# A change to a kernel

A Trainium2 kernel in Tile. Each change is traced through the code before it is run; then its result is given, and at the end why.

## The inputs

From the reference program:

~~~python
D_MODEL = 1024
BATCH = 1
SEQ = 512
DEPTH = 1
DEC_BATCH = 8
DEC_SEQ = 8
PAST_LEN = 4096
PAGE_SIZE = 128
MIX_WIDTH = 2 * D_MODEL
SSD_WIDTH = MIX_WIDTH // 2
RWKV_WIDTH = MIX_WIDTH - SSD_WIDTH
SSD_HEAD_DIM = 64
SSD_HEADS = SSD_WIDTH // SSD_HEAD_DIM
SSD_GROUPS = 2
SSD_HPG = SSD_HEADS // SSD_GROUPS
SSD_STATE = 128
SSD_CONV = 4
SSD_CHUNK = 128
SSD_CONV_DIM = SSD_WIDTH + 2 * SSD_GROUPS * SSD_STATE
RWKV_HEAD_DIM = 64
RWKV_HEADS = RWKV_WIDTH // RWKV_HEAD_DIM
DECAY_LORA = 64
AAA_LORA = 64
GATE_LORA = 128
RWKV_PROJ = 3 * RWKV_WIDTH + DECAY_LORA + AAA_LORA + GATE_LORA
IN_PROJ = SSD_WIDTH + SSD_CONV_DIM + SSD_HEADS + RWKV_PROJ
IN_SPLITS = (SSD_WIDTH, SSD_WIDTH + SSD_CONV_DIM, SSD_WIDTH + SSD_CONV_DIM + SSD_HEADS)
XBC_SPLITS = (SSD_WIDTH, SSD_WIDTH + SSD_GROUPS * SSD_STATE)
RWKV_SPLITS = (RWKV_WIDTH, 2 * RWKV_WIDTH, 3 * RWKV_WIDTH, 3 * RWKV_WIDTH + DECAY_LORA,
               3 * RWKV_WIDTH + DECAY_LORA + AAA_LORA)
PLE_DIM = 256
~~~

## The kernel

This version passes the check below. Parts that the changes do not touch are left out, as marked.

~~~python
import math
from contextlib import ExitStack
import concourse.bass as bass
import concourse.tile as tile
from concourse import mybir
from concourse.masks import make_identity
F32 = mybir.dt.float32
F32R = mybir.dt.float32r
AF = mybir.ActivationFunctionType
ALU = mybir.AluOpType
AX = mybir.AxisListType
PSUM = bass.MemoryType.PSUM
DRAM = bass.MemoryType.DRAM
P = 128
D = 1024
NT = 576
ND = 64
HALF = 288
KT = D // P
NFF = 22
C_DECAY = math.exp(-0.5)
EPS = 1e-6
GN_EPS = 64e-5
PV = {}
_at = 0
for _name, _n in (
    ("norm_mix", 8), ("shift_mu", 26), ("w0", 8), ("a0", 8), ("k_k", 8), ("k_a", 8), ("r_k", 8),
    ("ln_x_w", 8), ("ln_x_b", 8), ("conv_w", 48), ("conv_b", 12), ("d_skip", 8), ("ssd_norm", 8),
    ("norm_ffn", 8), ("norm_ple", 8), ("norm_final", 8),
# ... lines 30 to 32 left out
PV_COLS = _at
NSLOT = 10
SLOT = 603
RW_LORA, RW_GATE = 24, 25
G0AT = 5
NHELD = 1
PLE = 0
ZF = (2, 2, 1, 1)
FILL = (5, 4, 4, 4)
FP = ((1, 0, 1, 0, 1, 0, 0, 0), (1, 0, 1, 0, 1, 0, 0, 0), (1, 0, 1, 0, 1, 0, 0, 0), (1, 0, 0, 0, 1, 0, 0, 3))
def in_tiles(q):
    return [8 + 2 * q, 9 + 2 * q, 2 * q, 2 * q + 1, 16 + 2 * q, 17 + 2 * q]
CONV_BC = [8, 9, 10, 11]
CONV_X = [0, 1, 2, 3, 4, 5, 6, 7]
def projections():
    rest = [("xbc", c) for c in CONV_BC] + [("dt", 0)] + [("xbc", c) for c in CONV_X] + [("z", c) for c in range(8)]
    out = []
    for q in range(4):
        out += [(q, c) for c in in_tiles(q)]
        out += rest[:FILL[q]]
        rest = rest[FILL[q]:]
    return out + rest
def hybrid_step(ctx, tc, A):
    nc = tc.nc
    V, S, G, T = nc.vector, nc.scalar, nc.gpsimd, nc.tensor
    dbg = A.get("dbg")
    mark = A.get("mark", lambda s: None)
    cp = ctx.enter_context(tc.tile_pool(name="cp", bufs=1))
    wp = ctx.enter_context(tc.tile_pool(name="wp", bufs=2))
    xp = ctx.enter_context(tc.tile_pool(name="xp", bufs=8))
    lin = ctx.enter_context(tc.tile_pool(name="lin", bufs=2, space=PSUM))
    dp = ctx.enter_context(tc.tile_pool(name="dp", bufs=1, space=DRAM))
    uid = [0]
    def nm(s):
        uid[0] += 1
        return f"{s}_{uid[0]}"
    def act(out, in_, func=AF.Copy, scale=1.0, bias=0.0):
        S.activation(out, in_, func, bias=bias, scale=scale)
    lins, turn = [lin], [0]
    def lin_bank():
        turn[0] += 1
        return lins[turn[0] // 2 % len(lins)].tile([P, 1024], F32, tag="lin", name=nm("lin"))
    def lin_ps(off=224):
        return lin_bank()[:, off:off + NT]
    def bank(pool, tag, bufs):
        return pool.tile([P, 512], F32, tag=tag, name=nm(tag), bufs=bufs)
    HV = ((0, HALF), (HALF, NT))
    WIN = ((0, 0, 128), (1, 128, 128), (2, 256, 128), (3, 384, 128), (4, 448, 128))
    def const(name, shape, dt=F32):
        return cp.tile(shape, dt, tag=name, name=name)
# ... lines 83 to 88 left out
    V.tensor_scalar(nega[:], nega[:], -1.0, None, ALU.mult)
    def par(name, i=0):
        at, _ = PV[name]
        return pv[:, at + i:at + i + 1]
# ... lines 93 to 106 left out
    def keep(out, pattern, base, cm, op=ALU.is_ge):
        G.affine_select(out=out, in_=out, pattern=pattern, compare_op=op, fill=0.0, base=base,
                        channel_multiplier=cm)
# ... lines 110 to 126 left out
    at, _ = PV["w0"]
    V.tensor_scalar(hw[:, 0:16], pv[:, at:at + 16], 0.5, None, ALU.mult)
    at, _ = PV["conv_w"]
    V.tensor_scalar(hw[:, 16:76], pv[:, at:at + 60], 0.5, None, ALU.mult)
    omu = const("omu", [P, 26])
    at, n = PV["shift_mu"]
    V.tensor_scalar(omu[:], pv[:, at:at + n], -1.0, 1.0, ALU.mult, ALU.add)
    hka = const("hka", [P, 16])
    at, n = PV["k_a"]
# ... lines 136 to 139 left out
    def split(src, pool, tags, shape, lo_eng=None, hi=None, lo=None, **kw):
        hi = hi if hi is not None else pool.tile(shape, F32R, tag=tags[0], name=nm(tags[0]), **kw)
        lo = lo if lo is not None else pool.tile(shape, F32R, tag=tags[1], name=nm(tags[1]), **kw)
        act(hi[:], src)
        flip[0] += 1
        eng = lo_eng or (G if flip[0] % 2 else V)
        eng.tensor_tensor(lo[:], src, hi[:].bitcast(F32), ALU.subtract)
        return hi, lo
    def wsplit(src, n, hi=None, lo=None):
        raw = wp.tile([P, 512], F32, tag="raw", name=nm("raw"), bufs=3)
        nc.sync.dma_start(raw[:, 0:n], src)
        if hi is None:
            hi = wp.tile([P, 512], F32R, tag="whi", name=nm("whi"))
            lo = wp.tile([P, 512], F32R, tag="wlo", name=nm("wlo"))
        act(hi[:, 0:n], raw[:, 0:n])
        flip[0] += 1
        eng = G if flip[0] % 2 else V
        eng.tensor_tensor(lo[:, 0:n], raw[:, 0:n], hi[:, 0:n].bitcast(F32), ALU.subtract)
        return hi, lo
    ahead = []
    def wload(nk, hi=None, lo=None):
        if ahead:
            return ahead.pop(0)
        n = nk * P
        src = A["wts"][wat[0]:wat[0] + P * n].rearrange("(p n) -> p n", p=P)
        wat[0] += P * n
        return wsplit(src, n, hi, lo)
    def mm3(ps, whi, wlo, xhi, xlo, first, last, halves=None):
        for a, b in halves or HV:
            T.matmul(ps[:, a:b], whi, xhi[:, a:b], start=first, stop=False)
            T.matmul(ps[:, a:b], whi, xlo[:, a:b], start=False, stop=False)
            T.matmul(ps[:, a:b], wlo, xhi[:, a:b], start=False, stop=last)
    def linear(xs, ps):
        nk = len(xs)
        for k in range(0, nk, 4):
            b = min(4, nk - k)
            hi, lo = wload(b)
            for i in range(b):
                xh, xl = xs[k + i]
                mm3(ps, hi[:, i * P:(i + 1) * P], lo[:, i * P:(i + 1) * P], xh, xl, k + i == 0, k + i == nk - 1)
    def fsum(ps, w, x):
        for a, b in HV:
            T.matmul(ps[:, a:b], w, x[:, a:b], start=True, stop=True)
    mix = ExitStack()
    sp = mix.enter_context(tc.tile_pool(name="sp", bufs=1, side="right"))
    s2_ = ExitStack()
    s2 = s2_.enter_context(tc.tile_pool(name="s2", bufs=1, side="right"))
    early_ = ExitStack()
    se = early_.enter_context(tc.tile_pool(name="se", bufs=1))
    sq_ = mix.enter_context(tc.tile_pool(name="sq", bufs=1, space=PSUM))
    rmask = se.tile([P, NT], mybir.dt.bfloat16, tag="rmask", name="rmask")
# ... lines 191 to 193 left out
    sst = se.tile([P, 26, 9], F32, tag="sst", name="sst")
    nc.sync.dma_start(sst[:], A["s_shift"])
    sho = se.tile([P, 26, 9], F32, tag="sho", name="sho")
    def cx_ps():
        return bank(sq_, "cx", 2)
    def tr_ps():
        return bank(sq_, "tr", 1)
    def cb_ps():
        return bank(sq_, "cb", 1)
    def slot(name, shape=None, dt=F32):
        return se.tile(shape or [P, NT], dt, tag="s", name=nm(name), bufs=NSLOT)
    def cslot(name, shape=None, dt=F32):
        return sp.tile(shape or [P, NT], dt, tag="cv", name=nm(name), bufs=3)
    def dram(name, n, shape=(P, NT)):
        return [dp.tile(list(shape), F32, tag=f"{name}{j}", name=f"{name}_d{j}") for j in range(n)]
    gate_d, yr_d, pp_d, bv_d = dram("gate", 8), dram("yr", 8), dram("pp", 8), dram("bv", 8)
    xbc_d, sz_d = dram("xbc", 12), dram("sz", 8)
    dt_d = dp.tile([16, NT], F32, tag="dt", name="dt_d")
    mark('norm')
    xr = []
    for k in range(KT):
        x = slot("x")
        nc.sync.dma_start(x[:], A["xT"][k])
        xr.append(x)
        if k == 1:
            w0 = wload(4)
    ahead.append(w0)
    xu = [(se, sp)[i].tile([P, KT, NT], F32R, tag=f"G{i}", name=nm("xu")) for i in range(2)]
    XU, accs = [], [None, None]
    for k in range(KT):
        hi, lo = xu[0][:, k], xu[1][:, k]
        act(hi, xr[k][:], AF.Identity, scale=par("norm_mix", k))
        V.scalar_tensor_tensor(lo, xr[k][:], par("norm_mix", k), hi.bitcast(F32), ALU.mult, ALU.subtract)
        XU.append((hi, lo))
    for k in range(KT):
        sq = (se, sp)[k % 2].tile([P, NT], F32, tag=f"bk{k % 2}", name=nm("sq"), bufs=2)
        act(sq[:], xr[k][:], AF.Square)
        if accs[k % 2] is not None:
            (G, V)[k % 2].tensor_tensor(sq[:], sq[:], accs[k % 2][:], ALU.add)
        accs[k % 2] = sq
    V.tensor_tensor(accs[0][:], accs[0][:], accs[1][:], ALU.add)
    r0 = sp.tile([P, NT], F32, tag="gt", name=nm("rstd"), bufs=2)
    def rstd_by_token(acc, scale, a=0, b=NT, banks=None):
        t = None if banks else lin_bank()
        n = (b - a) // P
        ws = [(a + i * P, 0) for i in range(n)] + [(b - P, 64)] * ((b - a) % P // 64)
        st = banks[1][:, 96:96 + len(ws)] if banks else t[:, 600:600 + len(ws)]
        for i, (c, _) in enumerate(ws):
            T.matmul(st[:, i:i + 1], acc[:, c:c + P], ones[:, 0:1], start=True, stop=True)
        rn = cp.tile([P, 5], F32, tag="rn5", name=nm("rn5"), bufs=2)
        act(rn[:, 0:len(ws)], st, AF.Sqrt, scale=scale, bias=eps_t[:, 0:1])
        V.reciprocal(rn[:, 0:len(ws)], rn[:, 0:len(ws)])
        for i, (c, p) in enumerate(ws):
            o = c + p - a
            o = banks[o // 512][:, o % 512:o % 512 + P - p] if banks else t[:, o:o + P - p]
            T.matmul(o, rn[p:P, i:i + 1].to_broadcast([P - p, P]), ident[p:P, p:P],
                     start=True, stop=True)
        return None if banks else t[:, 0:b - a]
    def inv_rms():
        act(r0[:], rstd_by_token(accs[0], 1.0 / D))
    X = []
    def norm_x(n):
        for k in range(len(X), len(X) + n):
            V.scalar_tensor_tensor(xr[k][:], xr[k][:], par("norm_mix", k), r0[:], ALU.mult, ALU.mult)
            X.append(split(xr[k][:], xp, ("xhi", "xlo"), [P, NT]))
    def shifted(c, early=False, odd=False):
        ps = lin_ps()
        if early:
            linear(XU, ps)
            if early is not True:
                early()
            u = se.tile([P, NT], F32, tag="ar", name=nm("u"), bufs=2)
            V.tensor_tensor(u[:], ps, r0[:], ALU.mult)
            ps = u[:]
        else:
            linear(X, ps)
        t = sp.tile([P, NT], F32, tag="vo", name=nm("rw"), bufs=2) if odd else slot("rw")
        act(t[:], ps, AF.Identity, scale=omu[:, c:c + 1])
        mu = par("shift_mu", c)
        V.scalar_tensor_tensor(t[:, 0:65:8], sst[:, c, :], mu, t[:, 0:65:8], ALU.mult, ALU.add)
        V.scalar_tensor_tensor(t[:, ND + 1:NT], ps[:, ND:NT - 1], mu, t[:, ND + 1:NT], ALU.mult, ALU.add)
        t8, p8 = (a[:, 0:ND].rearrange("p (b t) -> p b t", b=8) for a in (t, ps))
        V.scalar_tensor_tensor(t8[:, :, 1:8], p8[:, :, 0:7], mu, t8[:, :, 1:8], ALU.mult, ALU.add)
        act(sho[:, c, 0:8], ps[:, 7:64:8])
        act(sho[:, c, 8:9], ps[:, NT - 1:NT])
        return t
    def conved(c):
        ps = lin_ps()
        linear(X, ps)
        cst = se.tile([P, 27], F32, tag="cst", name=nm("cst"), bufs=2)
        nc.sync.dma_start(cst[:], A["s_conv"][:, c, :])
        cso = se.tile([P, 27], F32, tag="cso", name=nm("cso"), bufs=2)
        E = cslot("E", [P, SLOT])
# ... lines 287 to 306 left out
    def zed(c):
        ps = lin_ps()
        linear(X, ps)
        h = cslot("hz")
        act(h[:], ps, AF.Copy, scale=0.5)
        th = cslot("thz")
        act(th[:], ps, AF.Tanh, scale=0.5)
        V.scalar_tensor_tensor(h[:], th[:], 1.0, h[:], ALU.add, ALU.mult)
        nc.sync.dma_start(sz_d[c][:], h[:])
    def dts():
        hi, lo = wsplit(A["wdt"], P)
        ps = lin_ps()[0:16]
# ... lines 319 to 326 left out
        V.scalar_tensor_tensor(x[:], x[:], 0.0, e[:], ALU.max, ALU.add)
        nc.sync.dma_start(dt_d[:], x[:])
    mark('lora')
    ul = shifted(RW_LORA, inv_rms)
    act(ul[0:64, :], ul[0:64, :], AF.Tanh)
    UL = split(ul[:], se, ("ulh", "ull"), [P, NT], bufs=1)
    def gate_in():
        ug = shifted(RW_GATE, True)
        act(ug[:], ug[:], AF.Tanh, scale=0.5)
        V.tensor_scalar(ug[:], ug[:], 0.5, 0.5, ALU.mult, ALU.add)
        return split(ug[:], sp, ("vo", "vo"), [P, NT], bufs=2)
    def gates(ugh):
        for h in range(2):
            gh, gl = wsplit(A["wg2"][:, h * 512:h * 512 + 512], 512)
            for jj in range(4):
                ps = lin_ps()
                mm3(ps, gh[:, jj * P:(jj + 1) * P], gl[:, jj * P:(jj + 1) * P], ugh[0], ugh[1], True, True)
                g = slot("g")
                act(g[:], ps)
                nc.sync.dma_start(gate_d[h * 4 + jj][:], g[:])
# ... lines 347 to 350 left out
    H = (slice(0, 64), slice(64, 128))
    jj2 = (0, 1)
    inverses = []
    for i in range(2):
        TT = (se, sp)[i].tile([P, 9, 2, 64], F32, tag=f"TT{i}", name=f"TT{i}")
        G.memset(TT[:], 0.0)
        inverses.append(TT)
    g9 = lambda t: t.rearrange("p (g t) -> p g t", g=9)
    class Quarter:
        pass
    todo = projections()
    Q = [Quarter() for _ in range(4)]
    for q, s in enumerate(Q):
        s.q, s.t = q, []
    def fill(n=1):
        for _ in range(min(n, len(todo))):
            which, c = todo.pop(0)
            mark(f'in{which}')
            if which == "xbc":
                conved(c)
            elif which == "z":
                zed(c)
            elif which == "dt":
                dts()
            else:
                Q[which].t.append(shifted(c, which == 0, which % 2 and len(Q[which].t) > 3))
    def fill_at(s, i):
        fill(FP[s.q][i])
    def fill_for(s):
        while len(s.t) < 6:
            fill()
        s.k, s.r, s.v = s.t[0:2], s.t[2:4], s.t[4:6]
    def token_sums(st, jj, sq):
        for w, a, n in WIN:
            T.matmul(st[:, w * 4 + jj * 2:w * 4 + jj * 2 + 2], sq[:, a:a + n], blk[:, 0:P:64], start=True, stop=True)
    def inv_norm(st, tag, scale, eps):
        rn = sp.tile([P, 20], F32, tag=tag, name=nm(tag), bufs=2)
        if eps:
            act(rn[:], st[:, 0:20], AF.Sqrt, scale=scale, bias=eps_t[:, 1:2])
        else:
            act(rn[:], st[:, 0:20], AF.Sqrt)
            V.tensor_scalar(rn[:], rn[:], 1e-12, None, ALU.max)
        V.reciprocal(rn[:], rn[:])
        return rn
    def by_channel(rn, jj, psum, tag):
        rnv = rn[:].rearrange("p (w h) -> p w h", w=5)[:, :, jj * 2:jj * 2 + 2].unsqueeze(3)
        if tag:
            rx = sp.tile([P, 5, 2, 64], F32, tag=tag, name=nm(tag), bufs=1)
            V.tensor_copy(rx[:], rnv.to_broadcast([P, 5, 2, 64]))
            rx4 = rx[:, 4]
        else:
            rx = slot("rx", [P, 4, 2, 64])
            V.tensor_copy(rx[:], rnv[:, 0:4].to_broadcast([P, 4, 2, 64]))
            rx4 = s2.tile([P, 2, 64], F32, tag="rx4", name=nm("rx4"))
            V.tensor_copy(rx4[:], rnv[:, 4].to_broadcast([P, 2, 64]))
        ps = psum()
        for w, a, n in WIN[:4]:
            T.matmul(ps[:, a:a + n], rx[:, w].rearrange("p a b -> p (a b)"), ident[:], start=True, stop=True)
        yield 0, 512, ps[:, 0:512]
        ps = psum()
        T.matmul(ps[:, 0:64], rx4[64:128].rearrange("p a b -> p (a b)"), ident[64:128, 64:128], start=True, stop=True)
        yield 512, NT, ps[:, 0:64]
    def prep(s):
        q = s.q
        mark(f'prep{q}')
        mid = q in (1, 2)
        s.AR = (se if mid else sp).tile([P, 2, 9, 64], F32, tag="ar" if mid else "arz", name=nm("ar"), bufs=1 + mid)
        s.G = (se, sp)[q % 2].tile([P, 9, 4, 128], F32, tag=f"G{q % 2}", name=nm("G"))
        s.PC = sp.tile([P, 2, 16], F32, tag="pc", name=nm("pc"), bufs=2)
        s.BK = []
        wl = wsplit(A["wl2"][:, q * 256:q * 256 + 256], 256)
        def lora(rows, jj, bias):
            ps = lin_ps()
            r = slice(rows * 64, rows * 64 + 64)
            c = slice(jj * P, jj * P + P)
            mm3(ps, wl[0][r, c], wl[1][r, c], UL[0][r, :], UL[1][r, :], True, True)
            t = slot("lo")
            act(t[:], ps, AF.Tanh, scale=0.5, bias=bias)
            return t
        st = cb_ps()
        for jj in jj2:
            j = 2 * q + jj
            sq = slot("sqk")
            act(sq[:], s.k[jj][:], AF.Square, scale=par("k_k", j))
            token_sums(st, jj, sq)
        fill_at(s, 0)
        mark(f'prep{q}')
        rn = inv_norm(st, "rn", 1.0, 0.0)
        for jj in jj2:
            j = 2 * q + jj
# ... lines 441 to 449 left out
            act(ip[:], ip[:], AF.Exp, scale=C_DECAY)
            V.tensor_tensor(s.AR[:, jj], g9(r[:]), g9(pb[:, 1:NT + 1]), ALU.mult)
            for e in range(2):
                act(s.G[H[e], :, 2 * jj + e, 64:128], s.AR[H[e], jj])
            G.tensor_copy(s.PC[:, jj, 0:8], pb[:, 8:65:8])
            G.tensor_copy(s.PC[:, jj, 8:16], pb[:, 128:NT + 1:64])
            G.memset(pb[:, 0:65:8], 1.0)
            G.memset(pb[:, 128:NT:64], 1.0)
            kk = slot("kk")
            for a0, b0, ps in by_channel(rn, jj, cb_ps, ""):
                V.scalar_tensor_tensor(kk[:, a0:b0], k[:, a0:b0], par("k_k", j), ps, ALU.mult, ALU.mult)
            bk = (se, sp)[q % 2].tile([P, 9, 2, 64], F32, tag=f"bk{q % 2}", name=nm("bk"), bufs=2)
            V.tensor_tensor(pb[:, 0:NT], kk[:], pb[:, 0:NT], ALU.mult)
            for e in range(2):
                act(s.G[H[e], :, 2 * jj + e, 0:64], g9(pb[H[e], 0:NT]))
# ... lines 465 to 467 left out
            for e in range(2):
                h = H[e]
                V.scalar_tensor_tensor(bk[h, :, e, :], g9(kk[h, :]), 0.5, g9(ip[h, :]), ALU.mult, ALU.mult)
                G.tensor_tensor(bk[h, :, 1 - e, :], g9(a[h, :]), g9(ip[h, :]), ALU.mult)
            V.scalar_tensor_tensor(r[:], r[:], par("r_k", j), a[:], ALU.mult, ALU.mult)
            fill_at(s, 2 + 2 * jj)
            mark(f'prep{q}')
# ... lines 475 to 478 left out
            nc.sync.dma_start(bv_d[j][:], t[:])
            s.BK.append(bk)
    def gram(s):
        mark(f'gram{s.q}')
        s.Lst = s2.tile([P, 9, 2, 64], F32, tag="Lst", name=nm("Lst"))
        for gs in ((0,), (1, 2), (3, 4), (5, 6), (7, 8)):
# ... lines 485 to 487 left out
            ps = lin.tile([P, 1024], F32, tag="lin", name=nm("lin"))
# ... lines 489 to 494 left out
            for e in range(2):
                pv5 = ps[:, e * 512:e * 512 + n * 256].rearrange("p (g h a t) -> p g h a t", g=n, h=2, a=2)
                V.tensor_tensor(s.Lst[H[e], gl], pv5[H[e], :, :, 0, :],
                                mk[H[e], 0].unsqueeze(1).unsqueeze(1).to_broadcast([64, n, 2, 64]), ALU.mult)
                act(s.G[H[1 - e], gl, e:4:2, 0:64], pv5[H[1 - e], :, :, 0, :])
                act(s.G[:, gl, e:4:2, 64:128], pv5[:, :, :, 1, :])
            for jj in jj2:
                G.tensor_tensor(s.G[:, gl, 2 * jj:2 * jj + 2, 64:128], s.G[:, gl, 2 * jj:2 * jj + 2, 64:128],
                                mk[:, 1].unsqueeze(1).unsqueeze(1).to_broadcast([P, n, 2, 64]), ALU.mult)
            for e in range(2):
                x = H[1 - e]
# ... lines 506 to 513 left out
    def decayed(s):
        for jj in jj2:
            t = s.BK[jj][:, 1:9].rearrange("p g a t -> p g (a t)")
            G.tensor_tensor(t, t, s.PC[:, jj, 8:16].unsqueeze(2).to_broadcast([P, 8, P]), ALU.mult)
    def solve(s):
        q = s.q
        mark(f'solve{q}')
        Ld = dp.tile([2, 2, 18, 32, 32], F32, tag=f"Ld{q}", name=f"Ld{q}")
        s.Td = dp.tile([2, 2, 18, 32, 32], F32, tag=f"Td{q}", name=f"Td{q}")
        s.Ad = dp.tile([2, 18, 32, 32], F32, tag=f"Ad{q}", name=f"Ad{q}")
        NB = 72
# ... lines 525 to 529 left out
        L = sp.tile([NB, 32, 32], F32, tag="L", name=nm("L"))
        nc.sync.dma_start(L[:], Ld[:].rearrange("z e g s t -> (z e g) s t"))
        Tt = s2.tile([NB, 32, 32], F32, tag="Tt", name=nm("Tt"))
# ... lines 533 to 535 left out
        tmp = s2.tile([NB, 256], F32, tag="tmp", name=nm("tmp"))
# ... lines 537 to 545 left out
    def combine(s):
        mark(f'comb{s.q}')
        TT = s.TT = inverses[s.q % 2]
        AA = s2.tile([P, 9, 2, 32], F32, tag="AA", name=nm("AA"))
# ... lines 550 to 584 left out
    def load_states(s):
        t = sp.tile([P, 8, 2, 64], F32, tag="L", name=nm("S0"))
        nc.sync.dma_start(t[:], A["s_wkv"][s.q])
        return t
    def start_states(s):
        S0 = load_states(s)
        Zp = cb_ps()
        Zv = Zp[:, 0:256].rearrange("p (j a t) -> p j a t", j=2, a=2)
        for jj in jj2:
            for e in range(2):
                ar = s.G[H[e], 0, 2 * jj + e, :].rearrange("p (a t) -> p a t", a=2)
                for b in range(8):
                    T.matmul(Zv[H[e], jj, :, b * 8:b * 8 + 8], S0[H[e], b, jj, :], ar[:, :, b * 8:b * 8 + 8],
                             start=True, stop=True)
        s.Z = sp.tile([P, 2, 2, 64], F32, tag="Z", name=nm("Z"))
        act(s.Z[:], Zv)
    def chain(s):
        TT = s.TT
        q, AR, Gt, BK, vv, PC = s.q, s.AR, s.G, s.BK, s.v, s.PC
        mark(f'chain{q}')
        SUV = [None] * 9
        def suv(g):
            if SUV[g] is None:
                SUV[g] = sp.tile([P, 2, 2, 2, 64], F32, tag="suv", name=nm("suv"), bufs=3)
            return SUV[g]
        def vput(g, e, ps):
            h = H[1 - e]
            src = ps[h].rearrange("p (j c) -> p j c", j=2)[:, :, e * 64:e * 64 + 64]
            act(suv(g)[h, :, e, :, :], src.unsqueeze(2).to_broadcast([64, 2, 2, 64]))
        def vwin(w):
            ps = tr_ps()
            for jj in jj2:
                T.transpose(ps[:, jj * P:(jj + 1) * P], vv[jj][:, w * 64:w * 64 + 128], ident[:])
            return ps[:, 0:256]
        bkt = {}
        def bktok(g):
            ps = tr_ps()
            for jj in jj2:
                T.transpose(ps[:, jj * P:(jj + 1) * P], BK[jj][:, g].rearrange("p a t -> p (a t)"), ident[:])
            t = sp.tile([P, 2, P], F32, tag="bkt", name=nm("bkt"), bufs=2)
            act(t[:].rearrange("p a c -> p (a c)"), ps[:, 0:256])
            bkt[g] = t
        def core(g):
# ... lines 628 to 633 left out
            xs = sp.tile([P, 2, 64], F32, tag="xs", name=nm("xs"), bufs=2)
            act(xs[:], xw[:, 0:2, :])
            ups = cx_ps()
            uw = ups[:].rearrange("p (j v) -> p j v", j=8)
            for jj in jj2:
                for e in range(2):
                    T.matmul(uw[H[e], jj, :], TT[H[e], g, jj, :], xs[H[e], jj, :], start=True, stop=True)
            act(sv[H[0], :, 0, 1, :], uw[H[0], 0:2, :], scale=-1.0)
            V.tensor_scalar(sv[H[1], :, 1, 1, :], uw[H[1], 0:2, :], -1.0, None, ALU.mult)
        def outp(g):
            sv = suv(g)
            ops = cx_ps()
            ow = ops[:].rearrange("p (j t) -> p j t", j=8)
            for jj in jj2:
                for e in range(2):
                    rho = s.Z[H[e], jj, 1, :] if g == 0 else AR[H[e], jj, g]
                    T.matmul(ow[H[e], jj, :], sv[H[e], jj, e, 0, :], rho, start=True, stop=False)
                    T.matmul(ow[H[e], jj, :], sv[:, jj, e, 1, :], Gt[:, g, 2 * jj + e, 64:128], start=False, stop=True)
            act(AR[:, :, g], ow[:, 0:2, :])
        def prompt_state(g):
            sv = suv(g)
            dps = cx_ps()
            dw = dps[:].rearrange("p (j v) -> p j v", j=8)
            for jj in jj2:
                for e in range(2):
                    T.matmul(dw[H[e], jj, :], bkt[g][:, jj, e * 64:e * 64 + 64], sv[:, jj, e, 1, :],
                             start=True, stop=True)
            so = None
            if g == 8:
                so = sp.tile([P, 2, 64], F32, tag="xs", name=nm("so"), bufs=2)
            for jj in jj2:
                for e in range(2):
                    h = H[e]
                    dst = so[h, jj] if g == 8 else suv(g + 1)[h, jj, e, 0, :]
                    V.scalar_tensor_tensor(dst, sv[h, jj, e, 0, :], PC[h, jj, 7 + g:8 + g], dw[h, jj, :],
                                           ALU.mult, ALU.add)
            if g == 8:
                nc.sync.dma_start(A["o_wkv_p"][q], so[:])
        def sampled():
            S0 = load_states(s)
            bktok(0)
            core(0)
            sv = suv(0)
            for jj in jj2:
                dps = cx_ps()
                for e in range(2):
                    um = sp.tile([P, 8, 64], F32, tag="gt", name=nm("um"), bufs=2)
                    G.tensor_tensor(um[:], sv[:, jj, e, 1, :].unsqueeze(1).to_broadcast([P, 8, 64]),
                                    dmb[:].unsqueeze(2).to_broadcast([P, 8, 64]), ALU.mult)
                    T.matmul(dps[H[e], :], bkt[0][:, jj, e * 64:e * 64 + 64], um[:].rearrange("p b v -> p (b v)"),
                             start=True, stop=True)
                V.tensor_tensor(S0[:, :, jj, :], dps[:].rearrange("p (b v) -> p b v", b=8), S0[:, :, jj, :], ALU.add)
                G.tensor_tensor(S0[:, :, jj, :], S0[:, :, jj, :], PC[:, jj, 0:8].unsqueeze(2).to_broadcast([P, 8, 64]),
                                ALU.mult)
            nc.sync.dma_start(A["o_wkv_s"][q], S0[:])
            outp(0)
        edge = tr_ps()
        for jj in jj2:
            T.matmul(edge[H[1], jj * P:jj * P + 64], vv[jj][H[0], 0:64], ident[H[0], 0:64], start=True, stop=True)
            T.matmul(edge[H[0], jj * P + 64:jj * P + 128], vv[jj][H[1], 512:576], ident[H[1], 64:128],
                     start=True, stop=True)
        vlast = sp.tile([64, 2, 64], F32, tag="vl", name=nm("vl"))
# ... lines 696 to 702 left out
        for e in range(2):
            G.tensor_copy(suv(0)[H[e], :, e, 0, :], ident[H[e], H[e]].unsqueeze(1).to_broadcast([64, 2, 64]))
        for g in range(1, 9):
            if g < 8:
# ... lines 707 to 709 left out
            else:
                act(suv(8)[0:64, :, 1, :, :], vlast[:].unsqueeze(2).to_broadcast([64, 2, 2, 64]))
            bktok(g)
            core(g)
# ... lines 714 to 716 left out
                sampled()
    YR = []
    def gate_bonus(j):
        if j < 6:
            gt, y = (sp.tile([P, NT], F32, tag="gt", name=nm(n), bufs=2)[:] for n in ("gt", "bvl"))
        else:
            t = sp.tile([P, 2, NT], F32, tag="bk1", name=nm("gb"), bufs=2)
            gt, y = t[:, 0], t[:, 1]
        nc.sync.dma_start(gt, gate_d[j][:])
        nc.sync.dma_start(y, bv_d[j][:])
        return gt, y
    def head_norm(s, ahead=()):
        q = s.q
        mark(f'gn{q}')
        st = tr_ps()[:, 0:20]
        Oc = []
        for jj in jj2:
            o = s.AR[:, jj].rearrange("p g t -> p (g t)")
            sq = sp.tile([P, NT], F32, tag="gt", name=nm("gsq"), bufs=2)
            for a, b in HV:
                pp = cx_ps()
                T.matmul(pp[:, 0:HALF], cen[:], o[:, a:b], start=True, stop=True)
                V.tensor_copy(o[:, a:b], pp[:, 0:HALF])
                act(sq[:, a:b], pp[:, 0:HALF], AF.Square)
            token_sums(st, jj, sq)
            Oc.append(o)
        rn = inv_norm(st, "gnr", 1.0 / 64, GN_EPS)
        for jj in jj2:
            j = 2 * q + jj
            o = Oc[jj]
            gt, y = ahead.pop(0) if ahead else gate_bonus(j)
            for a, b, ps in by_channel(rn, jj, cx_ps, "rxg"):
                V.scalar_tensor_tensor(o[:, a:b], o[:, a:b], par("ln_x_w", j), ps, ALU.mult, ALU.mult)
            (V if q == 3 else G).tensor_tensor(y, y, o, ALU.add)
            V.scalar_tensor_tensor(y, y, par("ln_x_b", j), gt, ALU.add, ALU.mult)
            if q < 3:
                nc.sync.dma_start(yr_d[j][:], y)
            else:
                YR.append(split(y, xp, ("xhi", "xlo"), [P, NT], lo_eng=G))
            if dbg:
                nc.sync.dma_start(A["d_yr"][j], y)
    def inverse(s):
        solve(s)
        fill_at(s, 7)
        combine(s)
    for s in Q:
# ... lines 763 to 770 left out
        if s.q < 3:
            inverse(s)
            chain(s)
            head_norm(s)
    while todo and todo[0][0] != "z":
        fill()
    nc.sync.dma_start(A["o_shift"], sho[:])
    early_.close()
    mix2 = ExitStack()
    me = mix2.enter_context(tc.tile_pool(name="me", bufs=1, reuse_waits="tile"))
    EARLY = ("r16", "bc", "xs", "tk", "Bt", "CBm", "CBd", "k4", "al", "dr", "DEC", "idr", "cmask")
    late = []
    def mt(name, shape, tag=None, bufs=1, dt=F32):
        tag = tag or name
        return (me if tag in EARLY else late[0] if tag == "xe" else late[1]).tile(shape, dt, tag=tag, name=nm(name), bufs=bufs)
    def r_ps():
        return bank(late[2], "r", 1)
    def y_ps():
        return bank(late[2], "y", 1)
    def d_ps():
        return bank(late[2], "d", 2)
    SW = ((0, 64), (64, 128), (192, 128), (320, 128), (448, 128))
    n4 = [0]
    def k4(name, shape, dt=F32):
        n4[0] += 1
        soon = (n4[0] - 1) % 9 < 5
        return mt(name, shape, tag="k4" if soon else "k4z", bufs=5 if soon else 4, dt=dt)
    def ple_proj():
        mark('ple_proj')
        PT = []
        for k in range(2):
            t = cslot("pt") if PLE == 0 else mt("yl", [P, NT], bufs=2)
            nc.sync.dma_start(t[:], A["pT"][k])
            PT.append(split(t[:], xp, ("xhi", "xlo"), [P, NT]))
        for c2 in range(4):
            hi, lo = wload(4)
            for i in range(2):
                c = 2 * c2 + i
                ps = lin_ps()
                for k in range(2):
                    o = (2 * i + k) * P
                    mm3(ps, hi[:, o:o + P], lo[:, o:o + P], PT[k][0], PT[k][1], k == 0, k == 1)
                t = cslot("pp") if PLE == 0 else mt("yl", [P, NT], bufs=2)
                act(t[:], ps)
                nc.sync.dma_start(pp_d[c][:], t[:])
    h16 = lambda t: t.rearrange("p (h v) -> p h v", v=64)
    def ssd():
# ... lines 818 to 830 left out
        BT, CT = BC[0:2], BC[2:4]
# ... lines 832 to 856 left out
        ps = big[:, 0:512]
# ... lines 858 to 867 left out
        ps = big[:, 512:1024]
        T.matmul(ps[:, 0:192], ones[0:16, :], dr[:].rearrange("p a b -> p (a b)"), start=True, stop=True)
        DEC = mt("DEC", [P, 12, 16])
# ... lines 871 to 932 left out
        def sampled_start():
            mark('ssddec')
            for h2 in range(2):
                R = d_ps()
# ... lines 937 to 957 left out
        def sampled(b):
            mark('ssddec')
            hd = mt("hd", [P, D], bufs=2)
            nc.sync.dma_start(hd[:], A["s_ssm"][b])
            yo = d_ps()
            for h in range(16):
                T.matmul(yo[(h % 2) * 64:(h % 2) * 64 + 64, (h // 2) * 8:(h // 2) * 8 + 8],
                         hd[:, h * 64:h * 64 + 64], cd[:, h, b * 8:b * 8 + 8], start=True, stop=True)
            bm = mt("bm", [64, 256], bufs=2)
            V.tensor_scalar(bm[:], Bt[0:64, 0, :], dmb[0:64, b:b + 1], None, ALU.mult)
            V.tensor_tensor(yoff[:, :, b * 8:b * 8 + 8], yoff[:, :, b * 8:b * 8 + 8],
                            yo[:, 0:64].rearrange("p (j t) -> p j t", j=8), ALU.add)
            for g in range(2):
                c = slice(g * 512, g * 512 + 512)
                G.tensor_tensor(h16(hd[:, c]), h16(hd[:, c]),
                                DEC[:, 4 + b, g * 8:g * 8 + 8].unsqueeze(2).to_broadcast([P, 8, 64]), ALU.mult)
                ps = d_ps()
                T.matmul(ps[:], bm[:, g * P:g * P + P], xed[0:64, c], start=True, stop=True)
                V.tensor_tensor(hd[:, c], hd[:, c], ps[:], ALU.add)
            nc.sync.dma_start(A["o_ssm_s"][b], hd[:])
        def prompt(j):
# ... lines 979 to 981 left out
            for e in range(2):
                h = 2 * j + e
                R = r_ps()
# ... lines 985 to 1002 left out
        def gated(g):
# ... lines 1004 to 1023 left out
            for i in range(4):
# ... lines 1025 to 1029 left out
                split(xs[j][:], None, (None, None), None, lo_eng=(V, G)[i % 2], hi=y2[:, 0], lo=y2[:, 1])
                YS.append((y2[:, 0], y2[:, 1]))
        sampled_start()
        for j in range(8):
# ... lines 1034 to 1041 left out
    YS = []
    steps = ssd()
    next(steps)
    inverse(Q[3])
    s2_.close()
    late.append(mix2.enter_context(tc.tile_pool(name="mf", bufs=1, reuse_waits="tile")))
    next(steps)
# ... lines 1049 to 1052 left out
    fill(99)
    if PLE == 0:
        ple_proj()
    def y_part(j, t):
        nc.sync.dma_start(t[:], yr_d[j][:])
        YR.append(split(t[:], xp, ("xhi", "xlo"), [P, NT], lo_eng=G))
    mark('yr')
    for j in range(6):
        y_part(j, cslot("yl"))
    mark('woutR')
    held = []
    for c in range(NHELD):
        ps = lin_ps()
        ws = []
        for k in range(8):
            if k % 4 == 0:
                hi, lo = wload(4)
            w = [t[:, k % 4 * P:k % 4 * P + P] for t in (hi, lo)]
            if k < 6:
                mm3(ps, *w, *YR[k], k == 0, False)
            else:
                ws.append(w)
        held.append((ps, ws))
    with tc.high_priority():
        head_norm(Q[3], [gate_bonus(6), gate_bonus(7)])
    mix.close()
    hp = ctx.enter_context(tc.tile_pool(name="hp", bufs=8, side="right", reuse_waits="tile"))
    late.append(mix2.enter_context(tc.tile_pool(name="mz", bufs=1, side="right", reuse_waits="tile")))
    late.append(mix2.enter_context(tc.tile_pool(name="ps2", bufs=1, space=PSUM, reuse_waits="tile")))
    hs = []
    def residual(c, ps):
        mark('woutR')
        h = hp.tile([P, NT], F32, tag="h", name=nm("h"))
        xl = mt("yl", [P, NT], bufs=2)
        nc.sync.dma_start(xl[:], A["xT"][c])
        V.tensor_tensor(h[:], ps, xl[:], ALU.add)
        hs.append(h)
    mark('woutR')
    for c, (ps, ws) in enumerate(held):
# ... lines 1092 to 1095 left out
        pass
    for c in range(NHELD, 8):
        mark('woutR')
        if c == PLE:
            ple_proj()
            mark('woutR')
        ps = lin_ps()
        linear(YR, ps)
        residual(c, ps)
    if PLE == 8:
        ple_proj()
    def after(c, h, gname, pool, tag, bufs, state):
        t = pool.tile([P, NT], F32, tag=tag, name=nm("hg"), bufs=bufs)
        V.tensor_scalar(t[:], h[:], par(gname, c), None, ALU.mult)
        state["x"].append(split(t[:], xp, ("xhi", "xlo"), [P, NT]))
        sq = pool.tile([P, NT], F32, tag=tag, name=nm("hsq"), bufs=bufs)
        act(sq[:], h[:], AF.Square)
        if c:
            (V if c == 7 else G).tensor_tensor(sq[:], sq[:], state["acc"][:], ALU.add)
        state["acc"] = sq
    def rstd_of(state):
        r = hp.tile([P, NT], F32, tag="rstd", name=nm("rstd"), bufs=1)
        act(r[:], rstd_by_token(state["acc"], 1.0 / D))
        return r
    mark('woutS')
    st = {"x": []}
    for c in range(8):
        ps = lin_ps()
        linear(YS, ps)
        V.tensor_tensor(hs[c][:], ps, hs[c][:], ALU.add)
        after(c, hs[c], "norm_ffn", me, "xs", 8, st)
    if dbg:
        for c in range(8):
            nc.sync.dma_start(A["d_h1"][c], hs[c][:])
    rs = rstd_of(st)
    mix2.close()
    mark('ffn')
    fp = ctx.enter_context(tc.tile_pool(name="fp", bufs=1, reuse_waits="tile"))
    lins.append(ctx.enter_context(tc.tile_pool(name="lin2", bufs=2, space=PSUM, reuse_waits="tile")))
    def ft(name, bufs=9):
        return fp.tile([P, NT], F32, tag="f", name=nm(name), bufs=bufs)
    XF = st["x"]
    AF2 = []
    for f in range(NFF):
        ps = lin_ps()
        linear(XF, ps)
        s_ = ft("sg")
        V.tensor_tensor(s_[:], ps, rs[:], ALU.mult)
        act(s_[:], s_[:], AF.Silu)
        ps = lin_ps()
        linear(XF, ps)
        V.tensor_tensor(s_[:], ps, s_[:], ALU.mult)
        AF2.append(split(s_[:], fp, (f"ah{f}", f"al{f}"), [P, NT], lo_eng=G))
    st = {"x": []}
    for c in range(8):
        ps = lin_ps()
        linear(AF2, ps)
        t = ft("dn")
        V.tensor_tensor(t[:], ps, rs[:], ALU.mult)
        G.tensor_tensor(hs[c][:], hs[c][:], t[:], ALU.add)
        after(c, hs[c], "norm_ple", fp, "f", 9, st)
    rs = rstd_of(st)
    mark('ple')
    XF = st["x"]
    WP, PL = [], []
    for c in range(8):
        pl = fp.tile([P, NT], F32, tag=f"a{'hl'[c // 6]}{16 + c % 6}", name=nm("pl"))
        nc.sync.dma_start(pl[:], pp_d[c][:])
        PL.append(pl)
    for a, b in ((0, 320), (320, NT)):
        n = b - a
        acc = None
        for c in range(8):
            if a == 0:
                WP.append([wload(4, *(fp.tile([P, 512], F32R, tag=f"a{p}{2 * c + i}", name=nm("wp")) for p in "hl"))
                           for i in range(2)])
            ps = lin_bank()[:, 0:n]
            for k in range(KT):
                hi, lo = (w[:, k % 4 * P:k % 4 * P + P] for w in WP[c][k // 4])
                xh, xl = (x[:, a:b] for x in XF[k])
                T.matmul(ps, hi, xh, start=k == 0, stop=False)
                T.matmul(ps, hi, xl, start=False, stop=False)
                T.matmul(ps, lo, xh, start=False, stop=k == KT - 1)
            t = ft("pg")[:, 0:n]
            sq = ft("sq")[:, 0:n]
            h = hs[c][:, a:b]
            V.tensor_tensor(t, ps, rs[:, a:b], ALU.mult)
            act(t, t, AF.Sigmoid)
            V.tensor_tensor(t, t, PL[c][:, a:b], ALU.mult)
            V.tensor_tensor(h, h, t, ALU.add)
            if c < 7:
                act(sq, h, AF.Square)
            else:
                V.tensor_tensor(sq, h, h, ALU.mult)
            if c:
                (V if c == 7 else G).tensor_tensor(sq, sq, acc, ALU.add)
            acc = sq
        ps = rstd_by_token(acc, 1.0 / D, 0, n)
        rl = ft("rs")[:, 0:n]
        act(rl, ps)
        for c in range(8):
            h = hs[c][:, a:b]
            if c in (2, 5):
                act(h, h, AF.Copy, scale=par("norm_final", c))
                G.tensor_tensor(h, h, rl, ALU.mult)
            else:
# ... lines 1202 to 1207 left out
    def cm(a, n=None):
        return np.ascontiguousarray(a.reshape(-1, P, *a.shape[1:]).swapaxes(0, 1))
# ... lines 1210 to 1241 left out
    def put(w, ks, cs):
        k = len(ks)
        b = w.reshape(-1, P, w.shape[1])[ks, :, cs * P:cs * P + P]
        blocks.append(np.ascontiguousarray(b.swapaxes(0, 1)).reshape(-1))
    def put_tile(w, k0, nk, c):
        k = 0
        while k < nk:
            b = min(4, nk - k)
            put(w, list(range(k0 + k, k0 + k + b)), c)
            k += b
# ... lines 1252 to 1273 left out
SHAPES = {
# ... lines 1275 to 1277 left out
NAMES = ("xT", "pT", "pv", "sm16", "s_shift", "s_conv", "s_ssm", "s_wkv", "wl2", "wg2", "wdt", "wts")
def kernel(**inputs):
# ... lines 1280 to 1284 left out
    A = {}
    for name in NAMES:
        a = arrays[name]
        A[name] = nc.dram_tensor(name, a.shape, mybir.dt.from_np(a.dtype), kind="ExternalInput").ap()
    for name, shape in SHAPES.items():
        A[name] = nc.dram_tensor(name, shape, F32, kind="ExternalOutput").ap()
# ... lines 1291 to 1297 left out
    sp = r["o_ssm_p"].reshape(P, 16, 64).transpose(1, 2, 0)
# ... lines 1299 to 1310 left out
~~~

## The check

Each version is built for the chip and then run in the instruction-level simulator with its race detector on. The run must end, and the outputs must be finite and agree with the reference within bounds. A version can fail by a data race, a semaphore race, a deadlock, NaN or inf, wrong values, a read of memory that it has not written, or a refusal by the build. The simulator fills memory that was never written with NaN and refuses most reads of bytes that still belong to an earlier tile. Tile gives a tile its slot at its first write; tiles of one tag take their slots in the order in which the code first writes them, while other ready work may be reordered; a deadlock over slots is found when the kernel is built. The race detector takes semaphore waits and drains, with what follows from them, as order. Queue order serves between TensorE's matmuls and transposes, except in the row-tile case below; on another engine it does not order a compute instruction's write after an earlier compute instruction's read, whatever the distance. It also counts as data races, when nothing orders them, two engines on one PSUM bank and 32-partition quadrant, reads included; two matmuls from different row tiles of one tiling mode into one bank and quadrant; and two Pool instructions in which different Q7 cores both read or both write the same 16 partitions, the cores being counted from each operand's start partition. A wait on an engine's compute instruction covers its earlier compute instructions. Most reads of SBUF or PSUM bytes last written under another tensor's name are refused, padding included.

## Change 1, to the kernel above

~~~diff
--- before.py
+++ after.py
@@ -37,6 +37,7 @@
 G0AT = 5
 NHELD = 1
 PLE = 0
+SQP = (1, 4)
 ZF = (2, 2, 1, 1)
 FILL = (5, 4, 4, 4)
 FP = ((1, 0, 1, 0, 1, 0, 0, 0), (1, 0, 1, 0, 1, 0, 0, 0), (1, 0, 1, 0, 1, 0, 0, 0), (1, 0, 0, 0, 1, 0, 0, 3))
@@ -180,6 +181,9 @@
     def fsum(ps, w, x):
         for a, b in HV:
             T.matmul(ps[:, a:b], w, x[:, a:b], start=True, stop=True)
+    hp = ctx.enter_context(tc.tile_pool(name="hp", bufs=1, side="right"))
+    def pair(name, shape=None):
+        return hp.tile(shape or [P, 2, NT], F32, tag="h", name=nm(name), bufs=4)
     mix = ExitStack()
     sp = mix.enter_context(tc.tile_pool(name="sp", bufs=1, side="right"))
     s2_ = ExitStack()
@@ -211,28 +215,34 @@
     dt_d = dp.tile([16, NT], F32, tag="dt", name="dt_d")
     mark('norm')
     xr = []
+    early_w = [wload(4)]
     for k in range(KT):
         x = slot("x")
         nc.sync.dma_start(x[:], A["xT"][k])
         xr.append(x)
-        if k == 1:
-            w0 = wload(4)
-    ahead.append(w0)
+        if k == 3:
+            early_w.append(wload(4))
+    ahead += early_w
     xu = [(se, sp)[i].tile([P, KT, NT], F32R, tag=f"G{i}", name=nm("xu")) for i in range(2)]
-    XU, accs = [], [None, None]
+    XU = []
     for k in range(KT):
         hi, lo = xu[0][:, k], xu[1][:, k]
         act(hi, xr[k][:], AF.Identity, scale=par("norm_mix", k))
         V.scalar_tensor_tensor(lo, xr[k][:], par("norm_mix", k), hi.bitcast(F32), ALU.mult, ALU.subtract)
         XU.append((hi, lo))
+    accs = {}
     for k in range(KT):
-        sq = (se, sp)[k % 2].tile([P, NT], F32, tag=f"bk{k % 2}", name=nm("sq"), bufs=2)
-        act(sq[:], xr[k][:], AF.Square)
-        if accs[k % 2] is not None:
-            (G, V)[k % 2].tensor_tensor(sq[:], sq[:], accs[k % 2][:], ALU.add)
-        accs[k % 2] = sq
-    V.tensor_tensor(accs[0][:], accs[0][:], accs[1][:], ALU.add)
-    r0 = sp.tile([P, NT], F32, tag="gt", name=nm("rstd"), bufs=2)
+        sq = pair("sq", [P, NT]) if k % 2 else se.tile([P, NT], F32, tag="bk0", name=nm("sq"), bufs=2)
+        e = G if k in SQP else V
+        if e is G:
+            G.tensor_tensor(sq[:], xr[k][:], xr[k][:], ALU.mult)
+        else:
+            act(sq[:], xr[k][:], AF.Square)
+        if e in accs:
+            e.tensor_tensor(sq[:], sq[:], accs[e][:], ALU.add)
+        accs[e] = sq
+    V.tensor_tensor(accs[V][:], accs[V][:], accs[G][:], ALU.add)
+    r0 = pair("rstd", [P, NT])
     def rstd_by_token(acc, scale, a=0, b=NT, banks=None):
         t = None if banks else lin_bank()
         n = (b - a) // P
@@ -249,8 +259,10 @@
             T.matmul(o, rn[p:P, i:i + 1].to_broadcast([P - p, P]), ident[p:P, p:P],
                      start=True, stop=True)
         return None if banks else t[:, 0:b - a]
-    def inv_rms():
-        act(r0[:], rstd_by_token(accs[0], 1.0 / D))
+    banks = cx_ps(), cx_ps()
+    rstd_by_token(accs[V], 1.0 / D, banks=banks)
+    act(r0[:, 0:512], banks[0][:])
+    act(r0[:, 512:NT], banks[1][:, 0:64])
     X = []
     def norm_x(n):
         for k in range(len(X), len(X) + n):
@@ -260,8 +272,6 @@
         ps = lin_ps()
         if early:
             linear(XU, ps)
-            if early is not True:
-                early()
             u = se.tile([P, NT], F32, tag="ar", name=nm("u"), bufs=2)
             V.tensor_tensor(u[:], ps, r0[:], ALU.mult)
             ps = u[:]
@@ -327,7 +337,7 @@
         V.scalar_tensor_tensor(x[:], x[:], 0.0, e[:], ALU.max, ALU.add)
         nc.sync.dma_start(dt_d[:], x[:])
     mark('lora')
-    ul = shifted(RW_LORA, inv_rms)
+    ul = shifted(RW_LORA, True)
     act(ul[0:64, :], ul[0:64, :], AF.Tanh)
     UL = split(ul[:], se, ("ulh", "ull"), [P, NT], bufs=1)
     def gate_in():
@@ -384,7 +394,7 @@
         for w, a, n in WIN:
             T.matmul(st[:, w * 4 + jj * 2:w * 4 + jj * 2 + 2], sq[:, a:a + n], blk[:, 0:P:64], start=True, stop=True)
     def inv_norm(st, tag, scale, eps):
-        rn = sp.tile([P, 20], F32, tag=tag, name=nm(tag), bufs=2)
+        rn = hp.tile([P, 20], F32, tag=tag, name=nm(tag), bufs=2)
         if eps:
             act(rn[:], st[:, 0:20], AF.Sqrt, scale=scale, bias=eps_t[:, 1:2])
         else:
@@ -395,7 +405,7 @@
     def by_channel(rn, jj, psum, tag):
         rnv = rn[:].rearrange("p (w h) -> p w h", w=5)[:, :, jj * 2:jj * 2 + 2].unsqueeze(3)
         if tag:
-            rx = sp.tile([P, 5, 2, 64], F32, tag=tag, name=nm(tag), bufs=1)
+            rx = hp.tile([P, 5, 2, 64], F32, tag="rstd", name=nm(tag), bufs=1)
             V.tensor_copy(rx[:], rnv.to_broadcast([P, 5, 2, 64]))
             rx4 = rx[:, 4]
         else:
@@ -414,7 +424,8 @@
         q = s.q
         mark(f'prep{q}')
         mid = q in (1, 2)
-        s.AR = (se if mid else sp).tile([P, 2, 9, 64], F32, tag="ar" if mid else "arz", name=nm("ar"), bufs=1 + mid)
+        shape = [P, 2, 9, 64]
+        s.AR = se.tile(shape, F32, tag="ar", name=nm("ar"), bufs=2) if mid else pair("ar", shape)
         s.G = (se, sp)[q % 2].tile([P, 9, 4, 128], F32, tag=f"G{q % 2}", name=nm("G"))
         s.PC = sp.tile([P, 2, 16], F32, tag="pc", name=nm("pc"), bufs=2)
         s.BK = []
@@ -458,7 +469,8 @@
             kk = slot("kk")
             for a0, b0, ps in by_channel(rn, jj, cb_ps, ""):
                 V.scalar_tensor_tensor(kk[:, a0:b0], k[:, a0:b0], par("k_k", j), ps, ALU.mult, ALU.mult)
-            bk = (se, sp)[q % 2].tile([P, 9, 2, 64], F32, tag=f"bk{q % 2}", name=nm("bk"), bufs=2)
+            shape = [P, 9, 2, 64]
+            bk = pair("bk", shape) if q % 2 else se.tile(shape, F32, tag="bk0", name=nm("bk"), bufs=2)
             V.tensor_tensor(pb[:, 0:NT], kk[:], pb[:, 0:NT], ALU.mult)
             for e in range(2):
                 act(s.G[H[e], :, 2 * jj + e, 0:64], g9(pb[H[e], 0:NT]))
@@ -676,11 +688,12 @@
             sv = suv(0)
             for jj in jj2:
                 dps = cx_ps()
+                ums = pair("um", [P, 2, 8, 64])
                 for e in range(2):
-                    um = sp.tile([P, 8, 64], F32, tag="gt", name=nm("um"), bufs=2)
-                    G.tensor_tensor(um[:], sv[:, jj, e, 1, :].unsqueeze(1).to_broadcast([P, 8, 64]),
+                    um = ums[:, e]
+                    G.tensor_tensor(um, sv[:, jj, e, 1, :].unsqueeze(1).to_broadcast([P, 8, 64]),
                                     dmb[:].unsqueeze(2).to_broadcast([P, 8, 64]), ALU.mult)
-                    T.matmul(dps[H[e], :], bkt[0][:, jj, e * 64:e * 64 + 64], um[:].rearrange("p b v -> p (b v)"),
+                    T.matmul(dps[H[e], :], bkt[0][:, jj, e * 64:e * 64 + 64], um.rearrange("p b v -> p (b v)"),
                              start=True, stop=True)
                 V.tensor_tensor(S0[:, :, jj, :], dps[:].rearrange("p (b v) -> p b v", b=8), S0[:, :, jj, :], ALU.add)
                 G.tensor_tensor(S0[:, :, jj, :], S0[:, :, jj, :], PC[:, jj, 0:8].unsqueeze(2).to_broadcast([P, 8, 64]),
@@ -717,27 +730,35 @@
                 sampled()
     YR = []
     def gate_bonus(j):
-        if j < 6:
-            gt, y = (sp.tile([P, NT], F32, tag="gt", name=nm(n), bufs=2)[:] for n in ("gt", "bvl"))
-        else:
-            t = sp.tile([P, 2, NT], F32, tag="bk1", name=nm("gb"), bufs=2)
-            gt, y = t[:, 0], t[:, 1]
+        t = pair("gb")
+        gt, y = t[:, 0], t[:, 1]
         nc.sync.dma_start(gt, gate_d[j][:])
         nc.sync.dma_start(y, bv_d[j][:])
         return gt, y
     def head_norm(s, ahead=()):
         q = s.q
         mark(f'gn{q}')
-        st = tr_ps()[:, 0:20]
+        if q < 3:
+            st, psum = tr_ps()[:, 0:20], cx_ps
+        else:
+            halves = []
+            def psum():
+                if not halves:
+                    t = lin_bank()
+                    halves.extend((t[:, 0:512], t[:, 512:1024]))
+                return halves.pop(0)
         Oc = []
+        sqs = pair("gsq")
         for jj in jj2:
             o = s.AR[:, jj].rearrange("p g t -> p (g t)")
-            sq = sp.tile([P, NT], F32, tag="gt", name=nm("gsq"), bufs=2)
+            sq = sqs[:, jj]
             for a, b in HV:
-                pp = cx_ps()
+                pp = psum()
                 T.matmul(pp[:, 0:HALF], cen[:], o[:, a:b], start=True, stop=True)
                 V.tensor_copy(o[:, a:b], pp[:, 0:HALF])
                 act(sq[:, a:b], pp[:, 0:HALF], AF.Square)
+            if q == 3 and jj == 0:
+                st = pp[:, 300:320]
             token_sums(st, jj, sq)
             Oc.append(o)
         rn = inv_norm(st, "gnr", 1.0 / 64, GN_EPS)
@@ -745,7 +766,7 @@
             j = 2 * q + jj
             o = Oc[jj]
             gt, y = ahead.pop(0) if ahead else gate_bonus(j)
-            for a, b, ps in by_channel(rn, jj, cx_ps, "rxg"):
+            for a, b, ps in by_channel(rn, jj, psum, "rxg"):
                 V.scalar_tensor_tensor(o[:, a:b], o[:, a:b], par("ln_x_w", j), ps, ALU.mult, ALU.mult)
             (V if q == 3 else G).tensor_tensor(y, y, o, ALU.add)
             V.scalar_tensor_tensor(y, y, par("ln_x_b", j), gt, ALU.add, ALU.mult)
@@ -1073,19 +1094,20 @@
             else:
                 ws.append(w)
         held.append((ps, ws))
+    mix.close()
+    late.append(mix2.enter_context(tc.tile_pool(name="mz", bufs=1, side="right", reuse_waits="tile")))
+    late.append(mix2.enter_context(tc.tile_pool(name="ps2", bufs=1, space=PSUM, reuse_waits="tile")))
     with tc.high_priority():
         head_norm(Q[3], [gate_bonus(6), gate_bonus(7)])
-    mix.close()
-    hp = ctx.enter_context(tc.tile_pool(name="hp", bufs=8, side="right", reuse_waits="tile"))
-    late.append(mix2.enter_context(tc.tile_pool(name="mz", bufs=1, side="right", reuse_waits="tile")))
-    late.append(mix2.enter_context(tc.tile_pool(name="ps2", bufs=1, space=PSUM, reuse_waits="tile")))
-    hs = []
+    hs, hpair = [], []
     def residual(c, ps):
         mark('woutR')
-        h = hp.tile([P, NT], F32, tag="h", name=nm("h"))
+        if c % 2 == 0:
+            hpair.append(pair("h"))
+        h = hpair[-1][:, c % 2]
         xl = mt("yl", [P, NT], bufs=2)
         nc.sync.dma_start(xl[:], A["xT"][c])
-        V.tensor_tensor(h[:], ps, xl[:], ALU.add)
+        V.tensor_tensor(h, ps, xl[:], ALU.add)
         hs.append(h)
     mark('woutR')
     for c, (ps, ws) in enumerate(held):
@@ -1106,27 +1128,27 @@
         ple_proj()
     def after(c, h, gname, pool, tag, bufs, state):
         t = pool.tile([P, NT], F32, tag=tag, name=nm("hg"), bufs=bufs)
-        V.tensor_scalar(t[:], h[:], par(gname, c), None, ALU.mult)
+        V.tensor_scalar(t[:], h, par(gname, c), None, ALU.mult)
         state["x"].append(split(t[:], xp, ("xhi", "xlo"), [P, NT]))
         sq = pool.tile([P, NT], F32, tag=tag, name=nm("hsq"), bufs=bufs)
-        act(sq[:], h[:], AF.Square)
+        act(sq[:], h, AF.Square)
         if c:
             (V if c == 7 else G).tensor_tensor(sq[:], sq[:], state["acc"][:], ALU.add)
         state["acc"] = sq
     def rstd_of(state):
-        r = hp.tile([P, NT], F32, tag="rstd", name=nm("rstd"), bufs=1)
-        act(r[:], rstd_by_token(state["acc"], 1.0 / D))
-        return r
+        r = hp.tile([P, 640], F32, tag="rstd", name=nm("rstd"), bufs=1)
+        act(r[:, 0:NT], rstd_by_token(state["acc"], 1.0 / D))
+        return r[:, 0:NT]
     mark('woutS')
     st = {"x": []}
     for c in range(8):
         ps = lin_ps()
         linear(YS, ps)
-        V.tensor_tensor(hs[c][:], ps, hs[c][:], ALU.add)
+        V.tensor_tensor(hs[c], ps, hs[c], ALU.add)
         after(c, hs[c], "norm_ffn", me, "xs", 8, st)
     if dbg:
         for c in range(8):
-            nc.sync.dma_start(A["d_h1"][c], hs[c][:])
+            nc.sync.dma_start(A["d_h1"][c], hs[c])
     rs = rstd_of(st)
     mix2.close()
     mark('ffn')
@@ -1140,7 +1162,7 @@
         ps = lin_ps()
         linear(XF, ps)
         s_ = ft("sg")
-        V.tensor_tensor(s_[:], ps, rs[:], ALU.mult)
+        V.tensor_tensor(s_[:], ps, rs, ALU.mult)
         act(s_[:], s_[:], AF.Silu)
         ps = lin_ps()
         linear(XF, ps)
@@ -1151,8 +1173,8 @@
         ps = lin_ps()
         linear(AF2, ps)
         t = ft("dn")
-        V.tensor_tensor(t[:], ps, rs[:], ALU.mult)
-        G.tensor_tensor(hs[c][:], hs[c][:], t[:], ALU.add)
+        V.tensor_tensor(t[:], ps, rs, ALU.mult)
+        G.tensor_tensor(hs[c], hs[c], t[:], ALU.add)
         after(c, hs[c], "norm_ple", fp, "f", 9, st)
     rs = rstd_of(st)
     mark('ple')
~~~

### Trace

**Step 1. The hunks in order.**
- `SQP = (1, 4)`: the indices whose square runs on Pool.
- New pool `hp` on the right side, opened before `mix`; `pair` gives tag "h", 4 slots of up to [P,2,NT] F32, 4608 bytes each.
- Input loads: two weight blocks taken early; `ahead` gets two entries.
- Sum of squares: odd squares in "h", even ones in `se` "bk0"; `accs` keyed by engine; `r0` in "h".
- `r0` is now made at once through two "cx" banks; `inv_rms` and the callback in `shifted` go.
- `inv_norm` and `by_channel` take `hp` tags ("rn", "gnr", "rstd") instead of `sp` ones.
- `prep`: AR for q=0 and 3, and `bk` for odd q, go to "h".
- `sampled`: one `ums` pair per jj.
- `gate_bonus`: always a pair.
- `head_norm`: for q=3 PSUM comes from `lin_bank()` in halves, and `st` is a slice of `pp`; `gsq` is one pair.
- `mix.close()`, "mz" and "ps2" move ahead of `head_norm(Q[3], ...)`.
- `h` becomes halves of four pairs; `rstd_of` uses [P,640]; later `[:]` are dropped.

**Step 2. Early weights.** `early_w = [wload(4)]` runs with `ahead` empty, and so does the second at k=3. They are blocks 0 and 1 of `wts`, in "whi"/"wlo" slots 0 and 1 (bufs 2). `linear(XU, ps)` with nk=8 pops block 0 at k=0 and block 1 at k=4. `ahead += early_w` extends in place the list that the closure reads. The order of the weights is kept.

**Step 3. Sum of squares.** k=0: V, sq0 in bk0. k=1: Pool, sq1 in "h". k=2: sq2 += sq0 on V, releasing sq0. k=3: sq3 += sq2. k=4: Pool, sq4 in sq0's slot, += sq1. k=5, 6, 7 continue on V; sq6 takes sq2's slot, whose last reader was the k=3 add. Finally sq7 += sq4. Does any of the 8 terms go missing? V holds 0, 2, 3, 5, 6, 7 and Pool 1, 4: all eight. Operands are SBUF F32, legal on Pool. In "h", sq1, sq3, sq5 and sq7 fill four slots; `r0` is the fifth and can take sq1's, released by the k=4 add, which does not need `r0`. No cycle arises.

**Step 4. `r0` through `banks`.** n=4, so `ws` has starts 0, 128, 256, 384 and (448, 64). `st` is banks[1] columns 96 to 100. The outputs are 0, 128, 256, 384 in banks[0], and o=512 gives banks[1][:, 0:64]. The last has K=64 on partitions 64 to 127; could it meet the `st` matmuls from another row position in banks[1]? It reads `rn`, which ScalarE makes from `st` and VectorE inverts, so the semaphore chain orders it behind them. The two activations read columns 0:512 and 0:64, all written. The values of `r0` cover all 576 tokens, and both "cx" banks are released afterwards.

**Step 5. "h" slots in the quarters.** q=0: AR, two `ums`, `gsq`, two gb. q=1: two `bk`, two `ums`, `gsq`, two gb. At most AR plus a few short ones, or two `bk` plus two `ums`, need to be live together. q=3: AR and two `bk` stay through the chain, leaving one slot for `ums`; can jj=1's pair wait for ever? jj=0's pair is released by its two matmuls, which read only it and `bkt[0]`; jj=1's Pool writes stand behind them without being needed by them. It moves. Afterwards gb6, gb7 and `gsq` take the slots of the `um` and the two `bk`, with AR in the fourth. The four `h` pairs follow in code order. Parts of `prep`, `chain` and the driving loop are left out, so the exact interleaving is not checked.

**Step 6. Pool lifetimes.** After `mix.close()`, does q=3's `head_norm` still use `sp` or `sq_`? `gsq` and gb are in `hp`; `rn` "gnr" and rx "rstd" in `hp`; AR in `hp`; splits in `xp`; PSUM from `lin`. No closed pool is entered. The rx tile is 5*2*64=640 floats, as the [P,640] of `rstd_of`.

**Step 7. PSUM of `head_norm(Q[3])`.** The pool reads `tile_pool(name="lin", bufs=2, space=PSUM)`, and every `lin_bank()` tile is [P,1024] F32, 4 KiB or two banks. At this point `lins` is `[lin]`; "lin2" is appended only after `mix2.close()`. So there are two slots.

First occupant: `held`. NHELD is 1, so c=0 takes `ps = lin_ps()` and runs `mm3(ps, *w, *YR[k], k == 0, False)` for k=0 to 5. For k=6 and 7 only the weights are put in `ws`. The tile stays in use until `for c, (ps, ws) in enumerate(held)` after `head_norm`; its body is left out, but the pending inputs are YR[6] and YR[7], appended in q=3's `head_norm`. This slot cannot be released before `head_norm` finishes.

Now the calls of `psum()` by hand:
- jj=0, (0,288): `halves` is empty, so tile X is taken, and half 0 is popped.
- jj=0, (288,576): half 1 of X is popped; `halves` is empty again. `pp` is X's half 1.
- `if q == 3 and jj == 0: st = pp[:, 300:320]`: `st` lives in X. `token_sums(st, 0, sq)` writes X.
- jj=1, (0,288): `halves` is empty, so `lin_bank()` gives a third tile Y, first written by `T.matmul(pp[:, 0:HALF], cen[:], o[:, a:b], ...)`.

Question: which slot can Y get? The held tile has one, X the other. X's later accessors are `token_sums(st, 1, sq)` and `inv_norm(st, "gnr", ...)`. `token_sums(st, 1, sq)` reads `sqs[:, 1]`, written by `act(sq[:, a:b], pp[:, 0:HALF], AF.Square)` from Y. So X's release needs Y's contents, and Y needs a slot from X or from the held tile.

**Step 8. Is there a way out of the cycle?** The held tile's release needs YR[6] and YR[7]; these need `by_channel(rn, ...)`, `rn` needs `inv_norm(st, ...)`, and that needs jj=1's sums, hence Y. Both slots are behind Y. Could Y be written before the held tile? The held tile's first write stands earlier in the code, and one tag's tiles are first written in code order; `tc.high_priority()` therefore cannot bring Y ahead. `halves` cannot serve from X, being empty after two pops. Before the change the statistic and `pp` lived in "tr" and "cx", outside `lin`, so the held tile did no harm. The cycle is Y → X → Y, with the other slot behind it too, on every schedule.

**Step 9. The rest, briefly.** `residual` writes halves `hpair[-1][:, c % 2]`, c=0 and 1 in the first pair, 6 and 7 in the fourth; later reads use the same views. `mt("yl")` uses `late[1]`, still "mz". `rs` is a 576-column view and is sliced with `a:b`. Nothing fails there.

**Step 10. Weighing.** The arithmetic, the "h" slots and the moved pool closings close on the printed lines. The `lin` pool does not: three mutually dependent tiles, held, X and Y, share two slots. It is certain on every schedule and is found while the kernel is built, ahead of any numerical result. The forecast is a slot deadlock in `head_norm(Q[3])`.

Verdict before the run: it deadlocks (chance of passing: 4 in 100).

### Result

The version deadlocked.

~~~text
DeadlockException: Deadlock detected!
Tile lin_1208_7850 (needed by I-7851, InstMatmult from kernel.py::757) is waiting for a slot of tag 'lin' of pool 'lin' (bufs=2); all of that tag's slots are held by lin_1197_7774, lin_1207_7838.
Tile whi_1369_8764 (needed by I-8766, InstActivation from kernel.py::71) is waiting for a slot of tag 'whi' of pool 'wp' (bufs=2); all of that tag's slots are held by whi_1202_7807, whi_1366_8734.
Tile hd_1253_8129 (needed by I-8130, InstDMACopy from kernel.py::982) is waiting for a slot of tag 'hd' of pool 'mz' (bufs=2); all of that tag's slots are held by hd_1236_8025, hd_1248_8098.
Tile yl_1380_8857 (needed by I-8858, InstDMACopy from kernel.py::1109) is waiting for a slot of tag 'yl' of pool 'mz' (bufs=2); all of that tag's slots are held by yl_1219_7910, yl_1371_8792.
Tile raw_1382_8861 (needed by I-8862, InstDMACopy from kernel.py::151) is waiting for a slot of tag 'raw' of pool 'wp' (bufs=3); all of that tag's slots are held by raw_1368_8762, raw_1373_8796, raw_1376_8826.
Tile bm_1255_8148 (needed by I-8149, InstTensorScalarPtr from kernel.py::988) is waiting for a slot of tag 'bm' of pool 'mz' (bufs=2); all of that tag's slots are held by bm_1238_8044, bm_1250_8117.
Tile r_1262_8181 (needed by I-8182, InstMatmult from kernel.py::1007) is waiting for a slot of tag 'r' of pool 'ps2' (bufs=1); all of that tag's slots are held by r_1259_8161.
Tile er_1261_8169 (needed by I-8170, InstActivation from kernel.py::71) is waiting for a slot of tag 'er' of pool 'mz' (bufs=2); all of that tag's slots are held by er_1244_8065, er_1247_8085.
Tile y_1258_8160 (needed by I-8174, InstMatmult from kernel.py::1020) is waiting for a slot of tag 'y' of pool 'ps2' (bufs=1); all of that tag's slots are held by y_1241_8056.
If the tiles on a line above must be live at the same time, raise bufs= for their tag or give some of them another tag.
  line 1313, in kernel: with tile.TileContext(nc, schedule_with_timeline_sim=True) as tc:
~~~

## Trying a fix

Steps 7 and 8 found it: `lin_1208_7850` is Y, first written by I-7851, and the slots' holders are the held tile `lin_1197_7774` and X, `lin_1207_7838`, which carries `st`. The repair has to serve jj=1 without a third tile, so `psum` hands X's two halves out in turn.

~~~diff
--- before.py
+++ after.py
@@ -747,5 +747,6 @@
                     t = lin_bank()
                     halves.extend((t[:, 0:512], t[:, 512:1024]))
-                return halves.pop(0)
+                halves.append(halves.pop(0))
+                return halves[-1]
         Oc = []
         sqs = pair("gsq")
~~~

`head_norm(Q[3])` now takes one `lin` tile beside the held one, two for two slots. The halves alternate, so `st` at columns 300:320 of half 1 clears jj=1's columns 0:288, and it is read before `by_channel` rewrites the halves. The 64-row matmul follows the sums through `rn`. The remaining risk is a second wait in left-out lines: the message also names `hd`, `er` and `y`, probably followers. Passing is likelier than not. Chance of passing: 77 in 100.

The patched version passed the check.

The patched version passed, though it was not run on a chip. The run confirms that two `lin` slots suffice once `psum` reuses X's halves, and that the waits on `hd`, `er` and `y` named in the forecast do not outlast the patch. The patch cures the fault and keeps `NHELD = 1` and the moved pools. It gives up a fresh tile for jj=1 and for `by_channel`, so later writes to a half wait for that half's readers. Another place to mend may be `st`, which could go outside pool `lin`, so that X could be released before Y is written; that was not run.

## Why change 1 failed

The deciding rule comes from the message: a tile waits while every slot of its tag is held. Before the change `NHELD = 1` was harmless, because `head_norm` took its PSUM from `tr_ps` and `cx_ps`, outside the held tile's pool.

On a chip. The build stops while the instructions are being ordered, so no program exists and nothing reaches a chip.

The trace in hindsight. The forecast was right. Step 7 decided it, by listing the held tile, X and Y by hand against `bufs=2`, and step 8 closed the ways out; both hold. Step 7 rested in part on the left-out body of the loop over `held`; the message, with two holders and one waiter on tag 'lin', supports that reading. Step 5 also left the interleaving of `prep` and `chain` unchecked; the message lists no wait on tag "h", and the patched version passed with those slots unchanged. The trace named no second fault, and the run showed none.

To carry over. When work done while a tile is held open takes tiles of that tile's own tag, count the tiles of the tag that must be live at once against `bufs`, including one whose slice still collects sums for a later iteration.
